# A change to a kernel

A Trainium2 kernel in Tile. Each change is traced through the code before it is run; then its result is given, and at the end why.

## The inputs

From the reference program:

~~~python
D_MODEL = 1024
BATCH = 1
SEQ = 1024
DEPTH = 2
N_MIXERS = 2
RMS_EPS = 1e-6
LN_EPS = 1e-5
GMLP_EXPAND = 2
GMLP_WIDTH = GMLP_EXPAND * D_MODEL
GMLP_CHUNK = 128
GMLP_GROUPS = 8
GMLP_GROUP_WIDTH = GMLP_WIDTH // GMLP_GROUPS
HEAD_DIM = 64
HEADS_PER_GROUP = D_MODEL // HEAD_DIM
DILATED_GROUPS = ((128, 1), (512, 4), (2048, 16))
N_DIL_GROUPS = len(DILATED_GROUPS)
ATTN_WIDTH = HEADS_PER_GROUP * HEAD_DIM
ATTN_BLOCK = 128
ROPE_THETA = 10000.0
N_A_LAYERS = (DEPTH + 1) // 2
N_B_LAYERS = DEPTH // 2
kernel_name = "hybrid_gmlp_dilated_attn_trunk"
_drawn_inputs = setup_inputs
def setup_inputs(seed: int = 0) -> dict:
    key = jax.random.key(seed)
    ks = jax.random.split(key, 12)
    D = D_MODEL
    x = jax.random.normal(ks[0], (BATCH, SEQ, D), jnp.float32)
    norm_pre = 1.0 + 0.05 * jax.random.normal(ks[1], (DEPTH, D), jnp.float32)
    norm_post = 1.0 + 0.05 * jax.random.normal(ks[2], (DEPTH, D), jnp.float32)
    a_w_in = jax.random.normal(ks[3], (N_A_LAYERS, D, 3 * GMLP_WIDTH), jnp.float32) * D ** -0.5
    a_ln_g = 1.0 + 0.05 * jax.random.normal(ks[4], (N_A_LAYERS, GMLP_WIDTH), jnp.float32)
    a_ln_b = 0.02 * jax.random.normal(ks[5], (N_A_LAYERS, GMLP_WIDTH), jnp.float32)
    a_w_s = jax.random.normal(ks[6], (N_A_LAYERS, GMLP_GROUPS, GMLP_CHUNK, GMLP_CHUNK), jnp.float32) * GMLP_CHUNK ** -0.5
    a_b_s = 1.0 + 0.1 * jax.random.normal(ks[7], (N_A_LAYERS, GMLP_GROUPS, GMLP_CHUNK), jnp.float32)
    a_w_out = jax.random.normal(ks[8], (N_A_LAYERS, GMLP_WIDTH, D), jnp.float32) * GMLP_WIDTH ** -0.5
    b_w_in = jax.random.normal(ks[9], (N_B_LAYERS, D, N_DIL_GROUPS * 3 * ATTN_WIDTH + ATTN_WIDTH), jnp.float32) * D ** -0.5
    b_w_out = jax.random.normal(ks[10], (N_B_LAYERS, ATTN_WIDTH, D), jnp.float32) * ATTN_WIDTH ** -0.5
    return {"x": x, "norm_pre": norm_pre, "norm_post": norm_post,
            "a_w_in": a_w_in, "a_ln_g": a_ln_g, "a_ln_b": a_ln_b, "a_w_s": a_w_s,
            "a_b_s": a_b_s, "a_w_out": a_w_out, "b_w_in": b_w_in, "b_w_out": b_w_out}
def setup_inputs(seed=0):
    import zlib
    import numpy as np
    out = dict(_drawn_inputs(seed))
    spreads = {}
    factors = {'a_ln_b': 5.168}
    for name, (base, spread) in spreads.items():
        noise = np.random.default_rng([zlib.crc32(name.encode()), seed]).standard_normal(out[name].shape)
        drawn = base * np.exp(spread * noise) if base else spread * noise
        out[name] = __import__('jax').numpy.asarray(drawn.astype(out[name].dtype))
    for name, factor in factors.items():
        out[name] = (out[name] * factor).astype(out[name].dtype)
    return out
~~~

## The kernel

This version passes the check below.

~~~python
from collections import deque
from contextlib import ExitStack
from itertools import chain
import concourse.bass as bass
import concourse.tile as tile
from concourse import mybir
from concourse._compat import with_exitstack
from concourse.masks import make_identity
F32 = mybir.dt.float32
F32R = mybir.dt.float32r
AF = mybir.ActivationFunctionType
ALU = mybir.AluOpType
P = 128
T = 1024
D = 1024
NT = T // P
NK = D // P
GW = 2048
NG = 8
HD = 64
RATE = 0.125
WAIT = 16
SOON = 300
SLOW = 4
RATE2 = 1.0
RATE3 = 0.16
RMS_EPS = 1e-6
LN_EPS = 1e-5
@with_exitstack
def trunk_kernel(
    ctx: ExitStack,
    tc: tile.TileContext,
    x: bass.AP,
    gpre: bass.AP,
    gpost: bass.AP,
    wv: bass.AP,
    wuz: bass.AP,
    lng: bass.AP,
    lnb: bass.AP,
    wst: bass.AP,
    bsp: bass.AP,
    woa: bass.AP,
    wb: bass.AP,
    wob: bass.AP,
    cosd: bass.AP,
    sind: bass.AP,
    maskd: bass.AP,
    mask2d: bass.AP,
    out: bass.AP,
):
    nc = tc.nc
    const = ctx.enter_context(tc.tile_pool(name="const", bufs=1))
    hpool = ctx.enter_context(tc.tile_pool(name="hpool", bufs=1))
    wp = ctx.enter_context(tc.tile_pool(name="wp", bufs=1))
    dram = ctx.enter_context(tc.tile_pool(name="dram", bufs=1, space=bass.MemoryType.DRAM))
    ps = ctx.enter_context(tc.tile_pool(name="ps", bufs=1, space=bass.MemoryType.PSUM))
    ident = const.tile([P, P], F32, name="ident")
    make_identity(nc, ident)
    nhalf = const.tile([P, 8], F32, name="nhalf")
    nc.vector.memset(nhalf, -0.5)
    x1d = dram.tile([T, D], F32, name="x1d")
    vd = [dram.tile([T, 256], F32, name=f"vd{g}") for g in range(NG)]
    yad = [dram.tile([P, T], F32, name=f"yad{c}") for c in range(16)]
    ybd = [dram.tile([P, T], F32, name=f"ybd{c}") for c in range(6)]
    od = [[[dram.tile([P, T], F32, name=f"od{q}_{pr}_{g}") for g in range(3)] for pr in range(2)] for q in range(4)]
    sd = [[dram.tile([T, 12], F32, name=f"sd{q}_{pr}") for pr in range(2)] for q in range(4)]
    wd = [[dram.tile([3, 2, T], F32, name=f"wd{q}_{pr}") for pr in range(2)] for q in range(4)]
    PSB = {"mm": 3, "s": 2, "t": 2, "o": 1}
    def psum(tag, shape, name):
        return ps.tile(shape, F32, tag=tag, bufs=PSB[tag], name=name)
    def mm3(pso, l_hi, l_lo, r_hi, r_lo, start, stop, chained=False):
        nc.tensor.matmul(out=pso, lhsT=l_hi, rhs=r_hi, start=start, stop=False, skip_group_check=chained)
        nc.tensor.matmul(out=pso, lhsT=l_hi, rhs=r_lo, start=False, stop=False, skip_group_check=chained)
        nc.tensor.matmul(out=pso, lhsT=l_lo, rhs=r_hi, start=False, stop=stop, skip_group_check=chained)
    def add(out, a, b, eng=None):
        (eng or nc.vector).tensor_tensor(out=out, in0=a, in1=b, op=ALU.add)
    def sub(out, a, b, eng=None):
        (eng or nc.vector).tensor_tensor(out=out, in0=a, in1=b, op=ALU.subtract)
    def mul(out, a, b, eng=None):
        (eng or nc.vector).tensor_tensor(out=out, in0=a, in1=b, op=ALU.mult)
    def split(hi, lo, src, lo_eng=None):
        nc.scalar.copy(out=hi, in_=src)
        sub(lo, src, hi.bitcast(F32), lo_eng)
    def rstd_of(pool, sq, name, given=None):
        ms = pool.tile([P, 1], F32, tag="ms", name=f"ms_{name}", bufs=4) if pool else given[:, 0:1]
        add(ms, sq[:, 0:1], sq[:, 1:2])
        nc.vector.tensor_scalar(out=ms, in0=ms, scalar1=1.0 / D, scalar2=RMS_EPS, op0=ALU.mult, op1=ALU.add)
        r = pool.tile([P, 1], F32, tag="rstd", name=f"rstd_{name}", bufs=4) if pool else given[:, 1:2]
        nc.gpsimd.tensor_tensor(out=r, in0=ms, in1=nhalf[:, 0:1], op=ALU.pow)
        return r
    def squares(pool, sq, dh, src, name, junk=None):
        if junk is None:
            junk = pool.tile([P, 512], F32, tag="junk", bufs=1, name=f"jk_{name}_{dh}")
        nc.scalar.activation(out=junk, in_=src, func=AF.Square, accum_out=sq[:, dh:dh + 1])
    def new_ops(name, which=range(1, 8), ops=None):
        his, los = ops or ({}, {})
        for i in which:
            his[i] = hpool.tile([P, 4, 512], F32R, tag=f"ohi{i}", name=f"{name}_hi{i}")
            los[i] = hpool.tile([P, 4, 512], F32R, tag=f"olo{i}", name=f"{name}_lo{i}")
        return his, los
    flip = [0]
    def put_op(ops, i, a, t, name):
        flip[0] ^= 1
        pt = psum("s" if flip[0] else "t", [P, 4, P], f"pt_{name}_{i}")
        for j in range(4):
            nc.tensor.transpose(out=pt[:, j, :], in_=a[:, j * P:(j + 1) * P], identity=ident)
        split(ops[0][i][:, :, t * P:(t + 1) * P], ops[1][i][:, :, t * P:(t + 1) * P], pt)
    def put_top(ops, h0, t, name):
        put_op(ops, 1, h0[:, 0:512], t, name)
        put_op(ops, 2, h0[:, 512:1024], t, name)
    def put_rest(pool, ops, h0, h1, t, name, first):
        a11, a12, a21, a22 = h0[:, 0:512], h0[:, 512:1024], h1[:, 0:512], h1[:, 512:1024]
        s1 = pool.tile([P, 512], F32, tag="sums", bufs=2, name=f"sums_{name}")
        add(s1, a21, a22)
        sub(a21, a11, a21, first)
        sub(a11, s1, a11, nc.gpsimd)
        sub(a12, a12, a11, nc.gpsimd)
        for i, a in ((4, a22), (5, s1), (7, a21), (6, a11), (3, a12)):
            put_op(ops, i, a, t, name)
    HALVES = (slice(0, 512), slice(512, 1024))
    def norm_rows(pool, h, xt, gb, name):
        sq = pool.tile([P, 2], F32, tag="sqn", name=f"sqn_{name}", bufs=4)
        for dh in range(2):
            squares(pool, sq, dh, xt[:, HALVES[dh]], name)
        r = rstd_of(pool, sq, name)
        for hs_ in HALVES:
            nc.vector.scalar_tensor_tensor(out=h[:, hs_], in0=xt[:, hs_], scalar=r, in1=gb[:, hs_], op0=ALU.mult, op1=ALU.mult)
    def wtile(pool, tag, shape, dt, name):
        return pool.tile(shape, dt, tag=tag, bufs=WBUF[id(pool)][tag], name=name)
    WBUF = {id(wp): {"wraw": 5, "wt": 3, "whi": 4, "wlo": 4}}
    class Right:
        def __init__(self, pool, src, shape, name):
            self.pool, self.src, self.shape, self.name = pool, src, shape, name
            self.b, self.raws, self.ops = {}, {}, {}
        def load(self):
            for j in (0, 2, 1, 3):
                self.b[j] = wtile(self.pool, "wraw", self.shape, F32, f"wb{j}_{self.name}")
                nc.sync.dma_start(out=self.b[j], in_=self.src(j))
        def only(self, i):
            j = {1: 0, 2: 2}[i]
            self.raws = {i: wtile(self.pool, "wraw", self.shape, F32, f"we{j}_{self.name}")}
            nc.sync.dma_start(out=self.raws[i], in_=self.src(j))
            self.get(i)
        def sums(self):
            b11, b12, b21, b22 = (self.b[j] for j in range(4))
            t1, t2, t4 = (wtile(self.pool, "wt", self.shape, F32, f"wt{j}_{self.name}") for j in (1, 2, 4))
            sub(t1, b12, b11, nc.gpsimd)
            sub(t2, b22, t1, nc.gpsimd)
            sub(b12, b22, b12, nc.gpsimd)
            sub(t4, b21, t2, nc.gpsimd)
            self.raws = {1: b11, 6: t2, 2: b21, 7: b12, 5: t1, 4: t4, 3: b22}
        def get(self, i):
            hi = wtile(self.pool, "whi", self.shape, F32R, f"whi{i}_{self.name}")
            lo = wtile(self.pool, "wlo", self.shape, F32R, f"wlo{i}_{self.name}")
            split(hi, lo, self.raws[i])
            self.ops[i] = (hi, lo)
    class Chunk:
        def __init__(self, name, tags, new, rights, product, consume, out=lambda th, ct: None, done=None, hooks=None):
            self.name, self.tags, self.new, self.rights = name, tags, new, rights
            self.product, self.consume, self.out, self.done = product, consume, out, done
            self.hooks = hooks or {}
            self.J = range(len(tags) // 3)
            self.loaded, self.ready = False, set()
        def load(self):
            if not self.loaded:
                self.loaded = True
                for w in self.rights:
                    w.load()
                for w in self.rights:
                    w.sums()
        def early(self, i):
            self.ready.add(i)
            for w in self.rights:
                w.only(i)
        def prep(self, i):
            if i not in self.ready:
                self.load()
                self.ready.add(i)
                for w in self.rights:
                    w.get(i)
        def banks(self, n):
            k = len(self.J)
            return [psum(t, [P, 512], f"p{n}{j}_{self.name}") for j, t in enumerate(self.tags[n * k:n * k + k])]
        def news(self, nm):
            return [self.new(f"{nm}_{j}_{self.name}") for j in self.J]
        def each(self, f, *lists):
            for j in self.J:
                f(*(x[j] for x in lists))
        def copied(self, nm, p):
            c = self.news(nm)
            self.each(lambda o, a: nc.scalar.copy(out=o, in_=a), c, p)
            return c
        def run(self, i):
            if i == 1:
                self.pb = self.banks(0)
            elif i == 2:
                self.pa = self.banks(1)
            elif i == 5:
                self.pc = self.banks(2)
            p = self.pa if i == 2 else self.pc if i in (5, 3) else self.pb
            yield from self.product(self, i, p, i in (1, 2, 5))
            if i == 1:
                self.s1 = self.copied("s1", p)
            elif i == 2:
                c = self.out(0, 0) or self.s1
                self.each(add, c, p, self.s1)
                self.consume(0, 0, c)
            elif i == 6:
                self.x1 = self.copied("x1", p)
            elif i == 7:
                x2 = self.copied("x2", p)
                c = self.out(1, 1) or x2
                self.each(add, c, self.pc, x2)
                self.consume(1, 1, c)
            elif i == 4:
                c = self.out(1, 0)
                if c:
                    self.each(lambda o, a: nc.scalar.copy(out=o, in_=a), c, p)
                self.consume(1, 0, c or p)
            elif i == 3:
                c = self.out(0, 1) or self.x1
                self.each(add, c, p, self.x1)
                self.consume(0, 1, c)
                if self.done:
                    self.done()
            if i in self.hooks:
                self.hooks[i]()
    def in_turn(chunks, early=False, banks=5):
        out, n = [], 0
        if early:
            a, b = chunks[:2]
            out = [(a, 1), (a, 2), (b, 1), (b, 2), (a, 6), (a, 5), (a, 7), (b, 6), (a, 4)]
            out += [(a, 3), (b, 5), (b, 7)] if banks == 3 else [(b, 5), (a, 3), (b, 7)]
            n = 2
        for c, last in zip(chunks[n:], [chunks[n - 1] if n else None, *chunks[n:]]):
            if banks == 3:
                out += [(c, 1), (last, 4), (last, 3), (c, 6), (c, 2), (c, 5), (c, 7)]
            else:
                out += [(c, 1), (last, 4), (c, 2), (last, 3), (c, 6), (c, 5), (c, 7)]
        out += [(chunks[-1], 4), (chunks[-1], 3)]
        return [(c, i) for c, i in out if c]
    def pipeline(tasks, ahead, then=()):
        full = [*tasks, *then]
        at = 0
        for n, (c, i) in enumerate(tasks):
            while at < min(len(full), n + ahead + 1):
                full[at][0].prep(full[at][1])
                at += 1
            for d, _ in full[at:at + 2]:
                d.load()
            yield from c.run(i)
    def proj_t(src, ops, new, name, consume, tags=("mm",) * 3, **more):
        w = Right(wp, lambda j: src[:, j], [P, 4, P], name)
        def product(chunk, i, pp, first):
            whi, wlo = w.ops[i]
            for k in range(4):
                mm3(pp[0], whi[:, k, :], wlo[:, k, :], ops[0][i][:, k, :], ops[1][i][:, k, :], first and k == 0, k == 3, True)
                yield
        if "out" in more:
            out = more.pop("out")
            more["out"] = lambda th, ct: [out(th, ct)]
        return Chunk(name, tags, new, [w], product, lambda th, ct, a: consume(th, ct, a[0]), **more)
    def run(gen):
        for _ in gen:
            pass
    actx = ExitStack()
    stp = actx.enter_context(tc.tile_pool(name="stp", bufs=1, reuse_waits="tile"))
    stats = stp.tile([P, NT, NG, 6], F32, name="stats")
    mv = stp.tile([P, NT, 2], F32, name="mv")
    lrs = stp.tile([P, NT], F32, name="lrs")
    lms = stp.tile([P, NT], F32, name="lms")
    aops = new_ops("a", (1, 2))
    with ExitStack() as vctx:
        vp = vctx.enter_context(tc.tile_pool(name="vp", bufs=1, reuse_waits="tile"))
        WBUF[id(vp)] = {"wraw": 4, "wt": 3, "whi": 3, "wlo": 3}
        sp = vctx.enter_context(tc.tile_pool(name="sp", bufs=1, reuse_waits="tile"))
        gb = sp.tile([P, D], F32, name="gb")
        row = {}
        a11 = sp.tile([P, 4, 512], F32, name="a11")
        def stand_in(tag, name):
            return hpool.tile([P, 4, 512], F32, tag=tag, name=name)
        a12, a21, a22 = stand_in("olo3", "a12"), stand_in("olo7", "a21"), stand_in("ohi3", "a22")
        kept = [[a11, a12], [a21, a22]]
        squared = stand_in("ohi6", "squared")
        def newv(n):
            return vp.tile([P, 512], F32, tag="vu", bufs=11, name=f"v_{n}")
        def fast(out, a, b, op):
            nc.vector.scalar_tensor_tensor(out=out, in0=a, scalar=1.0, in1=b, op0=ALU.mult, op1=op)
        def load_row(t):
            row[t] = sp.tile([P, D], F32, tag="row", bufs=4, name=f"row{t}")
            nc.sync.dma_start(out=row[t], in_=x[t * P:(t + 1) * P, :])
        def norm_row(t):
            sq = sp.tile([P, 2], F32, tag="sq", bufs=4, name=f"sqa_{t}")
            junk = squared[:, t % 2 * 2:t % 2 * 2 + 2, :].rearrange("p a b -> p (a b)")
            nc.scalar.activation(out=junk, in_=row[t], func=AF.Square, accum_out=sq[:, 0:1])
            nc.vector.tensor_scalar(out=sq[:, 0:1], in0=sq[:, 0:1], scalar1=1.0 / D, scalar2=RMS_EPS, op0=ALU.mult, op1=ALU.add)
            nc.gpsimd.tensor_tensor(out=sq[:, 1:2], in0=sq[:, 0:1], in1=nhalf[:, 0:1], op=ALU.pow)
            for hs_ in HALVES:
                nc.vector.scalar_tensor_tensor(out=row[t][:, hs_], in0=row[t][:, hs_], scalar=sq[:, 1:2], in1=gb[:, hs_], op0=ALU.mult, op1=ALU.mult)
        def turn_row(t):
            th, ts = t // 4, slice(t % 4 * P, t % 4 * P + P)
            for ch in range(2):
                pt = psum("t", [P, 4, P], f"pta_{t}_{ch}")
                for j in range(4):
                    nc.tensor.transpose(out=pt[:, j, :], in_=row[t][:, (4 * ch + j) * P:(4 * ch + j + 1) * P], identity=ident)
                if th == 0:
                    hi, lo = (aops[n][1 + ch][:, :, ts] for n in range(2))
                    nc.scalar.copy(out=hi, in_=pt)
                    fast(lo, pt, hi.bitcast(F32), ALU.subtract)
                nc.scalar.copy(out=kept[th][ch][:, :, ts], in_=pt)
        def put(i, src, eng=None):
            new_ops("a", (i,), aops)
            for j in range(4):
                hi, lo = aops[0][i][:, j, :], aops[1][i][:, j, :]
                nc.scalar.copy(out=hi, in_=src[:, j, :])
                if eng:
                    sub(lo, src[:, j, :], hi.bitcast(F32), eng)
                else:
                    fast(lo, src[:, j, :], hi.bitcast(F32), ALU.subtract)
        def v_weights(cv):
            return [Right(pool, lambda j, kh=kh: wv[cv, kh, :, j], [P, 2, 256], f"v{cv}{kh}") for kh, pool in enumerate((wp, vp))]
        def v_chunk(cv):
            wk = v_weights(cv)
            def product(chunk, i, pp, first):
                for j in range(2):
                    for jj in range(2):
                        ts = slice((2 * j + jj) * P, (2 * j + jj + 1) * P)
                        for k in range(4):
                            whi, wlo = wk[k // 2].ops[i]
                            mm3(pp[j][:, jj * 256:jj * 256 + 256], aops[0][i][:, k, ts], aops[1][i][:, k, ts], whi[:, k % 2, :], wlo[:, k % 2, :], first and jj == k == 0, k == 3, True)
                return ()
            def consume(th, nh, aps):
                g = 2 * cv + nh
                for j in range(2):
                    o = newv(f"c10_{j}_v{cv}") if (th, nh) == (1, 0) else aps[j]
                    nc.scalar.activation(out=o, in_=aps[j], func=AF.Gelu)
                    for jj in range(2):
                        t = 4 * th + 2 * j + jj
                        nc.vector.bn_stats(out=stats[:, t, g, :], in_=o[:, jj * 256:jj * 256 + 256])
                    r0 = (4 * th + 2 * j) * P
                    nc.sync.dma_start(out=vd[g][r0:r0 + 2 * P, :].rearrange("(b p) c -> p b c", p=P), in_=o.rearrange("p (b c) -> p b c", c=256))
            return Chunk(f"v{cv}", ("mm", "o" if cv % 2 else "mm", "s", "s", *(("s", "s") if cv == 1 else ("t", "t"))), newv, wk, product, consume)
        vs = [v_chunk(cv) for cv in range(4)]
        a, b, c, d = vs
        load_row(0)
        nc.sync.dma_start(out=gb, in_=gpre[0].partition_broadcast(P))
        a.early(1)
        load_row(1)
        load_row(2)
        b.early(1)
        load_row(3)
        for t in range(4):
            norm_row(t)
            turn_row(t)
        a.early(2)
        b.early(2)
        for t in range(4, NT):
            load_row(t)
        run(a.run(1))
        run(b.run(1))
        for t in range(4, NT):
            norm_row(t)
            turn_row(t)
        run(a.run(2))
        run(b.run(2))
        s1, s2, s3 = stand_in("ohi7", "s1"), stand_in("ohi4", "s2"), stand_in("olo4", "s3")
        def each(op, out, l, r):
            for j in range(4):
                fast(out[:, j, :], l[:, j, :], r[:, j, :], op)
        rest = [(a, 5), (a, 6), (a, 7), (b, 5), (b, 6), (a, 4), (a, 3), (b, 7), (c, 1), (b, 4), (b, 3)]
        rest += [(c, i) for i in (2, 6, 5, 7)]
        rest += [(d, 1), (c, 4), (d, 2), (c, 3)] + [(d, i) for i in (6, 5, 7, 4, 3)]
        a.prep(5)
        each(ALU.add, s1, a21, a22)
        put(5, s1)
        a.prep(6)
        each(ALU.subtract, s2, s1, a11)
        put(6, s2)
        each(ALU.subtract, s3, a11, a21)
        a.prep(7)
        put(7, s3)
        run(pipeline(rest[:2], 1, rest[2:]))
        each(ALU.subtract, a11, a12, s2)
        run(pipeline(rest[2:4], 1, rest[4:]))
        put(4, a22, nc.gpsimd)
        put(3, a11)
        run(pipeline(rest[4:], 1))
    for t in range(NT):
        nc.vector.bn_aggr(out=mv[:, t, :], in_=stats[:, t, :, :])
    nc.vector.tensor_scalar(out=lms, in0=mv[:, :, 1], scalar1=LN_EPS, scalar2=None, op0=ALU.add)
    nc.gpsimd.tensor_tensor(out=lrs, in0=lms, in1=nhalf, op=ALU.pow)
    yp = actx.enter_context(tc.tile_pool(name="yp", bufs=1, reuse_waits="tile"))
    with ExitStack() as uctx:
        ap = uctx.enter_context(tc.tile_pool(name="ap", bufs=1, reuse_waits="tile"))
        def newa(n):
            return ap.tile([P, 512], F32, tag="u", bufs=13, name=f"a_{n}")
        AT = ("mm", "t", "mm")
        def uz_chunks(g):
            us, got = {}, {}
            def fetch():
                v = ap.tile([P, NT, 256], F32, tag="v", bufs=2, name=f"v{g}")
                nc.sync.dma_start(out=v, in_=vd[g].rearrange("(b p) c -> p b c", p=P))
                lgb = ap.tile([P, 256], F32, tag="lgb", bufs=2, name=f"lgb{g}")
                lbb = ap.tile([P, 256], F32, tag="lbb", bufs=2, name=f"lbb{g}")
                nc.sync.dma_start(out=lgb, in_=lng[g].partition_broadcast(P))
                nc.sync.dma_start(out=lbb, in_=lnb[g].partition_broadcast(P))
                ws = ap.tile([P, P], F32, tag="ws", bufs=2, name=f"ws{g}")
                nc.sync.dma_start(out=ws, in_=wst[g])
                nc.gpsimd.affine_select(out=ws, in_=ws, pattern=[[1, P]], compare_op=ALU.is_ge, fill=0.0, base=0, channel_multiplier=-1)
                bb = ap.tile([P, P], F32, tag="bb", bufs=2, name=f"bb{g}")
                nc.sync.dma_start(out=bb, in_=bsp[g].partition_broadcast(P))
                got.update(v=v, lgb=lgb, lbb=lbb, ws=ws, bb=bb)
            def normalise():
                v = got["v"]
                for t in range(NT):
                    nc.vector.tensor_scalar(out=v[:, t, :], in0=v[:, t, :], scalar1=mv[:, t, 0:1], scalar2=lrs[:, t:t + 1], op0=ALU.subtract, op1=ALU.mult)
                mul(v, v, got["lgb"].unsqueeze(1).broadcast_to([P, NT, 256]))
                add(v, v, got["lbb"].unsqueeze(1).broadcast_to([P, NT, 256]))
            def u_out(th, ct, c):
                o = newa(f"u10_{g}") if (th, ct) == (1, 0) else c
                nc.scalar.activation(out=o, in_=c, func=AF.Gelu)
                us[th, ct] = o
            def z_out(th, ct, c):
                v, ws, bb = got["v"], got["ws"], got["bb"]
                sz = newa(f"z10_{g}") if (th, ct) == (1, 0) else c
                nc.scalar.activation(out=sz, in_=c, func=AF.Silu)
                psv = psum("s", [P, 4, P], f"psv_{g}_{ct}_{th}")
                for j in range(4):
                    nc.tensor.matmul(out=psv[:, j, :], lhsT=v[:, 4 * th + j, ct * P:ct * P + P], rhs=ws, start=True, stop=True)
                sv = newa(f"sv_{g}_{ct}_{th}")
                add(sv.rearrange("p (n t) -> p n t", t=P), psv, bb.unsqueeze(1).broadcast_to([P, 4, P]))
                mul(sz, sz, us[th, ct], nc.gpsimd)
                mul(sv, sv, sz)
                nc.sync.dma_start(out=yad[2 * g + ct][:, th * 512:th * 512 + 512], in_=sv)
            return [
                proj_t(wuz[2 * g], aops, newa, f"u{g}", u_out, AT, hooks={1: fetch, 6: normalise}),
                proj_t(wuz[2 * g + 1], aops, newa, f"z{g}", z_out, AT),
            ]
        run(pipeline(in_turn([c for g in range(NG) for c in uz_chunks(g)]), 3))
    WK = 9
    bops = new_ops("b")
    with ExitStack() as octx:
        op = octx.enter_context(tc.tile_pool(name="op", bufs=1, reuse_waits="tile"))
        gpb = op.tile([P, D], F32, name="gpb")
        nc.sync.dma_start(out=gpb, in_=gpost[0].partition_broadcast(P))
        g1b = op.tile([P, D], F32, name="g1b")
        nc.sync.dma_start(out=g1b, in_=gpre[1].partition_broadcast(P))
        yts, sq2, hs = {}, {}, {}
        turn = [0]
        def wout_unit(tiles, dh):
            nm = f"{dh}_{tiles[0]}_{len(tiles)}"
            ds_ = slice(dh * 512, dh * 512 + 512)
            h0, h1 = tiles[0] // 4, tiles[-1] // 4 + 1
            nt = len(tiles) // (h1 - h0)
            po = {}
            for t in tiles:
                turn[0] = (turn[0] + 1) % 4
                po[t] = psum("mm" if turn[0] else "o", [P, 512], f"po_{dh}_{t}")
                if t not in yts:
                    yts[t] = op.tile([P, D], F32, tag="wk", bufs=WK, name=f"yt_{t}")
                    sq2[t] = op.tile([P, 2], F32, tag="sq2", bufs=8, name=f"sq2_{t}")
            for c in range(16):
                wr = wtile(wp, "wraw", [P, 512], F32, f"wr_{nm}_{c}")
                nc.sync.dma_start(out=wr, in_=woa[c, dh])
                oh = wtile(wp, "whi", [P, 512], F32R, f"oh_{nm}_{c}")
                ol = wtile(wp, "wlo", [P, 512], F32R, f"ol_{nm}_{c}")
                split(oh, ol, wr)
                yr = yp.tile([P, h1 - h0, nt, P], F32, tag="yr", bufs=4, name=f"yr_{nm}_{c}")
                t0 = tiles[0] % 4 * P
                nc.sync.dma_start(out=yr.rearrange("p h n t -> p h (n t)"), in_=yad[c].rearrange("p (h t) -> p h t", h=2)[:, h0:h1, t0:t0 + nt * P])
                yh = yp.tile([P, len(tiles), P], F32R, tag="yh", bufs=3, name=f"yh_{nm}_{c}")
                yl = yp.tile([P, len(tiles), P], F32R, tag="yl", bufs=3, name=f"yl_{nm}_{c}")
                split(yh, yl, yr.rearrange("p h n t -> p (h n) t"))
                for n, t in enumerate(tiles):
                    mm3(po[t], yh[:, n, :], yl[:, n, :], oh, ol, c == 0, c == 15)
            for t in tiles:
                squares(op, sq2[t], dh, po[t], f"o{t}")
                mul(yts[t][:, ds_], po[t], gpb[:, ds_])
        def post(t):
            r = rstd_of(op, sq2[t], f"pa_{t}")
            xt = op.tile([P, D], F32, tag="wk", bufs=WK, name=f"xr_{t}")
            nc.sync.dma_start(out=xt, in_=x[t * P:(t + 1) * P, :])
            for hs_ in HALVES:
                nc.vector.scalar_tensor_tensor(out=xt[:, hs_], in0=yts[t][:, hs_], scalar=r, in1=xt[:, hs_], op0=ALU.mult, op1=ALU.add)
            nc.sync.dma_start(out=x1d[t * P:(t + 1) * P, :], in_=xt)
            norm_rows(op, yts[t], xt, g1b, f"b{t}")
            hs[t] = yts[t]
            if t < 4:
                put_top(bops, hs[t], t, f"b{t}")
            else:
                put_rest(op, bops, hs[t - 4], hs[t], t - 4, f"b{t - 4}", nc.vector)
        wout_unit((0, 1, 4, 5), 0)
        wout_unit((0, 1, 4, 5), 1)
        for t in (0, 4, 1, 5):
            post(t)
        wout_unit((2, 3, 6, 7), 0)
        wout_unit((2, 3), 1)
        post(2)
        post(3)
        wout_unit((6, 7), 1)
        post(6)
        post(7)
    actx.close()
    bctx = ExitStack()
    bp = bctx.enter_context(tc.tile_pool(name="bp", bufs=1, reuse_waits="tile"))
    def toks(a, g, b0, nb):
        if g == 0:
            return a[:, b0 * P:(b0 + nb) * P]
        if g == 1:
            n = b0 % 2
            return a.rearrange("p (l r) -> p r l", r=4)[:, b0 // 2, n * P:(n + nb) * P]
        return a.rearrange("p (l r) -> p r l", r=8)[:, b0, :]
    RUNS = (1, 4, 8)
    def by_token(a, g):
        return a if g == 0 else a.rearrange("p (l r) -> p r l", r=RUNS[g])
    def by_block(a, g):
        return a if g == 0 else a.rearrange("p (r l) -> p r l", r=RUNS[g])
    def block(a, g, b, prev=0):
        if g == 0:
            return a[:, (b - prev) * P:(b + 1) * P].rearrange("p (n l) -> p n l", l=P)
        if g == 1:
            return a.rearrange("p (n r l) -> p r n l", n=2, r=4)[:, b // 2, b % 2 - prev:b % 2 + 1, :]
        return a.rearrange("p (b n l) -> p b n l", b=8, n=1)[:, b]
    def half_of(a, g, th):
        if g == 2:
            return a.rearrange("p (b n l) -> p n b l", b=8, n=2)[:, th]
        return by_block(a[:, th * 512:th * 512 + 512], g)
    cos_t = bp.tile([P, T], F32, name="cos_t")
    sin_t = bp.tile([P, T], F32, name="sin_t")
    mask = bp.tile([P, 256], F32, name="mask")
    mask2 = bp.tile([P, P], F32, name="mask2")
    nc.sync.dma_start(out=cos_t, in_=cosd)
    nc.sync.dma_start(out=sin_t, in_=sind)
    nc.sync.dma_start(out=mask, in_=maskd)
    nc.sync.dma_start(out=mask2, in_=mask2d)
    def newb(n):
        return bp.tile([P, 512], F32, tag="u", bufs=9, name=f"b_{n}")
    def qk_tile(n):
        return bp.tile([P, T], F32, tag="qk", bufs=5, name=n)
    def v_tile(n):
        return bp.tile([P, D], F32, tag="V", bufs=2, name=n)
    VS, QK, SZ, TURN = {}, {}, {}, {}
    YL = {}
    def v_chunk(q, g):
        vts = {}
        def out(th, ct):
            if ct not in vts:
                vts[ct] = qk_tile(f"vt_{q}_{g}_{ct}")
            return vts[ct][:, th * 512:th * 512 + 512]
        def turned(pr):
            V = v_tile(f"V_{q}_{g}_{pr}").rearrange("p (b h d) -> p b h d", b=8, h=2)
            for b4 in range(2):
                pt = psum("t", [P, 4, P], f"pvt_{q}_{g}_{pr}_{b4}")
                for j in range(4):
                    nc.tensor.transpose(out=pt[:, j, :], in_=toks(vts[pr], g, 4 * b4 + j, 1), identity=ident)
                nc.scalar.copy(out=V[:, 4 * b4:4 * b4 + 4].rearrange("p j h d -> p j (h d)"), in_=pt)
            VS[q, g, pr] = V
            yield
        def done():
            TURN[q, g] = turned(1)
            later(turned(0), 4)
        return proj_t(wb[q * 10 + g * 3], bops, newb, f"bv{q}{g}", lambda th, ct, o: None, out=out, done=done)
    def qk_chunk(q, g, pr):
        nm = f"{q}_{g}_{pr}"
        got = {}
        def qk_out(th, xy, a):
            ts = slice(th * 512, th * 512 + 512)
            c = newb(f"c{xy}{th}_{nm}")
            mul(by_block(c, g), by_token(a, g), by_token(cos_t[:, ts], g))
            s_ = newb(f"s10_{nm}") if (th, xy) == (1, 0) else a
            mul(s_, a, sin_t[:, ts])
            got[th, xy] = (c, s_)
            if (th, 1 - xy) not in got:
                return
            if not QK.get((q, g, pr)):
                QK[q, g, pr] = (qk_tile(f"Q_{nm}"), qk_tile(f"K_{nm}"))
            Qt, Kt = QK[q, g, pr]
            xc, xs = got[th, 0]
            yc, ys = got[th, 1]
            sub(by_block(xc, g), by_block(xc, g), by_token(ys, g))
            add(by_block(yc, g), by_block(yc, g), by_token(xs, g))
            for i, (dst, o) in enumerate(((Qt, 0), (Qt, 64), (Kt, 0), (Kt, 64))):
                nc.sync.dma_start(out=half_of(dst[o:o + 32, :], g, th), in_=by_block(xc[32 * i:32 * i + 32, :], g))
                nc.sync.dma_start(out=half_of(dst[o + 32:o + 64, :], g, th), in_=by_block(yc[32 * i:32 * i + 32, :], g))
        def done():
            later(lambda: attention(q, g, pr), WAIT)
            if (q, g, pr) == (3, 2, 1):
                rate[0] = RATE3
        return proj_t(wb[q * 10 + g * 3 + 1 + pr], bops, newb, f"bqk{nm}", qk_out, done=done)
    def z_chunk(q):
        def z_out(th, ct, c):
            o = newb(f"z10_{q}") if (th, ct) == (1, 0) else c
            nc.scalar.activation(out=o, in_=c, func=AF.Silu)
            if q == 3:
                SZ[q, th, ct] = o
                return
            while (q, ct, th) not in merged:
                step_slow()
            y, kept = newb(f"y_{q}_{ct}_{th}"), ybd[2 * q + ct][:, HALVES[th]]
            nc.sync.dma_start(out=y, in_=kept)
            mul(o, o, y, nc.gpsimd)
            nc.sync.dma_start(out=kept, in_=o)
        return proj_t(wb[q * 10 + 9], bops, newb, f"bz{q}", z_out, hooks={2: lambda: prep(0), 7: lambda: prep(1)} if q == 3 else None)
    merged, through = set(), set()
    slow = deque()
    class Unit:
        def __init__(self, att, u):
            self.q, self.g, self.pr, self.st = att
            self.n = 4 if self.g == 2 else 2
            self.b, self.last = self.n * u, self.n * u + self.n == 8
            self.nm = f"{self.q}_{self.g}_{self.pr}_{u}"
            self.lone = self.g == 2
            if self.lone:
                self.use = [[j] for j in range(4)]
            else:
                self.use = [[2 * j + kk for kk in range(0 if self.prev(self.b + j) else 1, 2)] for j in range(2)]
            self.first = self.use[0][0]
        def prev(self, b):
            return (self.g == 0 and b > 0) or (self.g == 1 and b % 2 == 1)
        def scores(self):
            Qt, Kt = QK[self.q, self.g, self.pr]
            pss = [psum("s", [P, 512], f"s_{self.nm}_{hh}") for hh in range(2)]
            for j, use in enumerate(self.use):
                b, cs = self.b + j, slice(use[0] * P, use[-1] * P + P)
                for hh in range(2):
                    hs_ = slice(64 * hh, 64 * hh + 64)
                    q_ = block(Qt[hs_, :], self.g, b)
                    k_ = block(Kt[hs_, :], self.g, b, len(use) - 1)
                    nc.tensor.matmul(out=pss[hh][:, cs].rearrange("p (n l) -> p n l", l=k_.shape[2]), lhsT=q_, rhs=k_, start=True, stop=True)
            self.S = [bp.tile([P, 512], F32, tag="St", bufs=2, name=f"St_{self.nm}_{hh}") for hh in range(2)]
            with tc.high_priority(SOON):
                for j, use in enumerate(self.use):
                    cs = slice(use[0] * P, use[-1] * P + P)
                    mk = mask2 if self.lone else mask[:, use[0] % 2 * P:256]
                    for hh in range(2):
                        m, z = (self.st[:, self.b + j, hh, i:i + 1] for i in range(2))
                        nc.vector.tensor_tensor_reduce(
                            out=self.S[hh][:, cs], in0=pss[hh][:, cs], in1=mk, scale=-0.125, scalar=3.0e38,
                            op0=ALU.add, op1=ALU.min, accum_out=m)
                        nc.scalar.activation(out=self.S[hh][:, cs], in_=self.S[hh][:, cs], func=AF.Exp, scale=-1.0, bias=m, accum_out=z)
            if self.last:
                self.stats_out()
        def stats_out(self):
            sv, ws, to = self.st.rearrange("p b h s -> p b (h s)"), slice(4 * self.g, 4 * self.g + 4), sd[self.q][self.pr]
            if self.g == 0:
                nc.sync.dma_start(out=to.rearrange("(b i) w -> i b w", i=P)[:, :, ws], in_=sv)
            elif self.g == 1:
                for n in range(2):
                    nc.sync.dma_start(
                        out=to.rearrange("(n i r) w -> n i r w", i=P, r=4)[n, :, :, ws],
                        in_=sv.rearrange("p (r n) w -> n p r w", n=2)[n])
            else:
                nc.sync.dma_start(out=to.rearrange("(i b) w -> i b w", b=8)[:, :, ws], in_=sv)
        def transp(self):
            self.PT = bp.tile([P, 2, 4, P], F32, tag="PT", bufs=2, name=f"PT_{self.nm}")
            pT = [psum("t", [P, 4, P], f"pT_{self.nm}_{hh}") for hh in range(2)]
            for hh in range(2):
                for use in self.use:
                    for k in use:
                        nc.tensor.transpose(out=pT[hh][:, k, :], in_=self.S[hh][:, k * P:k * P + P], identity=ident)
                with tc.high_priority(SOON):
                    nc.scalar.copy(out=self.PT[:, hh, self.first:], in_=pT[hh][:, self.first:])
        def values(self):
            V, w = VS[self.q, self.g, self.pr], self.n * P
            po = psum("o", [P, w], f"po_{self.nm}")
            if self.lone:
                todo = [(self.b + j, j, 1, j * P) for j in range(4)]
            else:
                todo = [(self.b, 1, 2, 0), (self.b + 1, 3, 1, P)]
                if self.first == 0:
                    todo.insert(0, (self.b - 1, 0, 1, 0))
            for n, (kb, k, m, o) in enumerate(todo):
                for hh in range(2):
                    nc.tensor.matmul(
                        out=po[64 * hh:64 * hh + 64, o:o + m * P], lhsT=V[:, kb, hh, :], rhs=self.PT[:, hh, k:k + m, :].rearrange("p k i -> p (k i)"),
                        start=n == 0, stop=n == len(todo) - 1, skip_group_check=True)
            oT = bp.tile([P, 512], F32, tag="oT", bufs=1, name=f"oT_{self.nm}")[:, 0:w]
            with tc.high_priority(SOON):
                nc.scalar.copy(out=oT, in_=po)
            nc.sync.dma_start(out=od[self.q][self.pr][self.g][:, self.b * P:self.b * P + w], in_=oT)
            if self.last:
                through.add((self.q, self.g, self.pr))
            if self.last and self.g == 2 and self.q < 3:
                slow.append(merge(self.q, self.pr))
    def attention(q, g, pr):
        st = bp.tile([P, 8, 2, 2], F32, tag="st", bufs=2, name=f"st_{q}_{g}_{pr}")
        units = [Unit((q, g, pr, st), u) for u in range(2 if g == 2 else 4)]
        return units[:2] + [TURN.pop((q, g))] + units[2:] if pr == 0 else units
    going = [None, None]
    def attend(unit):
        if going[0]:
            going[0].transp()
        if going[1]:
            going[1].values()
        if unit:
            unit.scores()
        going[:] = [unit, going[0]]
    def merge(q, pr, last=False):
        c, nm = 2 * q + pr, f"{q}_{pr}"
        if last:
            os_ = [qk_tile(f"mo_{nm}_{g}") for g in range(3 - pr)] + [v_tile(f"mo_{nm}_2")] * pr
            for g in range(3):
                nc.sync.dma_start(out=os_[g], in_=od[q][pr][g])
            yield
        mg = bp.tile([P, 8, 12], F32, tag="mg", bufs=1, name=f"mg_{nm}")
        nc.sync.dma_start(out=mg, in_=sd[q][pr].rearrange("(b i) w -> i b w", i=P))
        yield
        yield
        mv_ = mg.rearrange("p b (g h s) -> p b g h s", g=3, h=2)
        nmx, sm = mv_[:, :, :, :, 0], mv_[:, :, :, :, 1]
        e = bp.tile([P, 3, 2, 8], F32, tag="e", bufs=1, name=f"e_{nm}")
        eg = [e[:, g].rearrange("p h b -> p b h") for g in range(3)]
        nc.vector.tensor_tensor(out=eg[1], in0=nmx[:, :, 0], in1=nmx[:, :, 1], op=ALU.min)
        nc.vector.tensor_tensor(out=eg[0], in0=eg[1], in1=nmx[:, :, 2], op=ALU.min)
        for g in (2, 1, 0):
            sub(eg[g], eg[0], nmx[:, :, g])
        nc.scalar.activation(out=e, in_=e, func=AF.Exp)
        for g in range(3):
            mul(sm[:, :, g], sm[:, :, g], eg[g])
        total = sm[:, :, 0]
        add(total, total, sm[:, :, 1])
        add(total, total, sm[:, :, 2])
        nc.vector.reciprocal(out=total, in_=total)
        for g in range(3):
            mul(eg[g], eg[g], total)
        yield
        if not last:
            yield
            yield
            yield
        wt_ = psum("t", [P, P], f"wT_{nm}")
        nc.tensor.transpose(out=wt_[0:48, :], in_=e.rearrange("p g h b -> p (g h b)"), identity=ident)
        wT = bp.tile([P, 512], F32, tag="oT", bufs=1, name=f"wTs_{nm}")[0:48, 0:P]
        nc.scalar.copy(out=wT, in_=wt_[0:48, :])
        nc.sync.dma_start(out=wd[q][pr].rearrange("g h (b i) -> (g h b) i", i=P), in_=wT)
        yield
        def load(th, g):
            o = bp.tile([P, 512], F32, tag="mo", bufs=2, name=f"mo_{nm}_{th}_{g}")
            w = bp.tile([P, 512], F32, tag="mw", bufs=2, name=f"mw_{nm}_{th}_{g}")
            src = od[q][pr][g]
            if g == 0:
                nc.sync.dma_start(out=o, in_=src[:, HALVES[th]])
            elif g == 1:
                nc.sync.dma_start(out=o.rearrange("p (r i) -> p r i", r=4), in_=src.rearrange("p (r n i) -> n p r i", r=4, n=2)[th])
            else:
                nc.sync.dma_start(out=o.rearrange("p (b i) -> p b i", b=8), in_=src.rearrange("p (b n i) -> n p b i", b=8, n=2)[th])
            for h in range(2):
                nc.sync.dma_start(out=w[64 * h:64 * h + 64, :], in_=wd[q][pr][g, h, HALVES[th]].partition_broadcast(64))
            return o, w
        def weighted(g, ow):
            o, w = ow
            wv_ = w.rearrange("p (i r) -> p i r", r=RUNS[g])
            mul(wv_, o.rearrange("p (r i) -> p i r", r=RUNS[g]), wv_)
            return w
        if last:
            def whole(tag):
                return bp.tile([P, D], F32, tag=tag, bufs=2, name=f"mw_{tag}_{nm}")
            wide = [whole("V"), None, cos_t] if pr == 0 else [sin_t, whole("PT"), whole("PT")]
            ws_ = [[w[:, hs_] for hs_ in HALVES] if w is not None else
                   [bp.tile([P, 512], F32, tag="mo", bufs=2, name=f"mwh_{nm}_{th}") for th in range(2)] for w in wide]
            def spread(g, h, cols, tile_, hs_):
                nc.sync.dma_start(out=tile_[64 * h:64 * h + 64, cols], in_=wd[q][pr][g, h, hs_].partition_broadcast(64))
            for g in range(3):
                for h in range(2):
                    if (pr, g) == (0, 1):
                        for th in range(2):
                            spread(g, h, slice(0, 512), ws_[g][th], HALVES[th])
                    else:
                        spread(g, h, slice(0, D), wide[g], slice(0, D))
            yield
            for th in range(2):
                ows = []
                for g in range(3):
                    wv_ = ws_[g][th].rearrange("p (i r) -> p i r", r=RUNS[g])
                    ov = os_[g].rearrange("p (r n i) -> p n r i", n=2, r=RUNS[g])[:, th] if g else os_[0][:, HALVES[th]].unsqueeze(1)
                    mul(wv_, ov.rearrange("p r i -> p i r"), wv_)
                    ows.append(ws_[g][th])
                add(ows[0], ows[0], ows[1])
                add(ows[0], ows[0], ows[2])
                sz = SZ[q, th, pr]
                mul(sz, ows[0], sz)
                split(YL[c][:, 0, HALVES[th]], YL[c][:, 1, HALVES[th]], sz)
                yield
            return
        for th in range(2):
            ow0, ow1 = load(th, 0), load(th, 1)
            yield
            acc = ow0[0]
            mul(acc, acc, ow0[1])
            ow2 = load(th, 2)
            add(acc, acc, weighted(1, ow1))
            yield
            add(acc, acc, weighted(2, ow2))
            nc.sync.dma_start(out=ybd[c][:, HALVES[th]], in_=acc)
            merged.add((q, pr, th))
            yield
    side = deque()
    credit, rate = [0.5], [RATE]
    now = [0]
    def later(work, wait=0):
        side.append((now[0] + wait, work))
    def step_side(force=False):
        while side:
            at, work = side[0]
            if at > now[0] and not force:
                return False
            if isinstance(work, Unit):
                side.popleft()
                attend(work)
                return True
            if callable(work):
                side.popleft()
                side.extendleft((at, w) for w in reversed(work()))
                continue
            try:
                next(work)
                return True
            except StopIteration:
                side.popleft()
        if force and any(going):
            attend(None)
            return True
        return False
    def step_slow():
        while slow:
            try:
                next(slow[0])
                return
            except StopIteration:
                slow.popleft()
    def drive(gen):
        for _ in gen:
            now[0] += 1
            if now[0] % SLOW == 0:
                step_slow()
            credit[0] = min(credit[0] + rate[0], 2.0)
            if credit[0] >= 1.0:
                credit[0] -= 1.0
                step_side()
    htags = [f"o{w}{i}" for i in (6, 2, 5, 7, 4, 3) for w in ("hi", "lo")]
    WO = []
    def wo_tile(c, his, los):
        WO.append((his, los))
        for dh in range(2):
            wr = wtile(wp, "wraw", [P, 512], F32, f"bwr_{c}_{dh}")
            nc.sync.dma_start(out=wr, in_=wob[c, dh])
            split(his[dh], los[dh], wr)
    def prep(c):
        YL[c] = hpool.tile([P, 2, T], F32R, tag=htags[2 * c], name=f"yl{c}")
        w = hpool.tile([P, 2, D], F32R, tag=htags[2 * c + 1], name=f"wo{c}")
        wo_tile(c, *([w[:, i, hs_] for hs_ in HALVES] for i in range(2)))
        for th in range(2):
            yr = wtile(wp, "wt", [P, 512], F32, f"byr_{c}_{th}")
            nc.sync.dma_start(out=yr, in_=ybd[c][:, HALVES[th]])
            split(YL[c][:, 0, HALVES[th]], YL[c][:, 1, HALVES[th]], yr, nc.gpsimd)
    chunks = []
    for q in range(4):
        for g in range(3):
            chunks += [v_chunk(q, g), qk_chunk(q, g, 0), qk_chunk(q, g, 1)]
            if 0 < q < 3 and g == 1:
                chunks.append(z_chunk(q - 1))
    chunks += [z_chunk(2), z_chunk(3)]
    tasks = in_turn(chunks, True, 3)
    run(pipeline(tasks[:4], 3, tasks[4:]))
    with tc.manual_schedule(engines={mybir.EngineType.PE}):
        drive(pipeline(tasks[4:], 3))
    for c in (6, 7):
        YL[c] = hpool.tile([P, 2, T], F32R, tag=("ohi1", "olo1")[c - 6], name=f"yl{c}")
    while slow:
        step_slow()
    part = [(t, dh) for t in range(NT) for dh in range(2)]
    PO = {}
    def out_mm(t, dh, cs, tag):
        if (t, dh) not in PO:
            PO[t, dh] = psum(tag, [P, 512], f"bpo_{t}_{dh}")
        tsl = slice(t * P, (t + 1) * P)
        for c in cs:
            mm3(PO[t, dh], YL[c][:, 0, tsl], YL[c][:, 1, tsl], WO[c][0][dh], WO[c][1][dh], c == 0, c == 7)
    def fill():
        for c in range(6):
            if c < 4:
                prep(c + 2)
            for n in range(3):
                out_mm(*part[n], [c], "mm")
                yield
        while step_side(True):
            pass
        for c in (6, 7):
            wo_tile(c, *([wtile(wp, t_, [P, 512], F32R, f"{t_}o{c}{dh}") for dh in range(2)] for t_ in ("whi", "wlo")))
        for n, tag in ((3, "s"), (4, "s"), (5, "o"), (6, "t"), (7, "t")):
            for c in range(6):
                out_mm(*part[n], [c], tag)
                yield
    def ending():
        m = merge(3, 0, True)
        while step_side(True):
            if (3, 2, 0) in through:
                next(m, None)
            yield
        yield from m
        yield from merge(3, 1, True)
    rest = ending()
    for n, _ in enumerate(fill()):
        if (n + 1) * RATE2 // 1 > n * RATE2 // 1:
            next(rest, None)
    run(rest)
    gqb = [bp.tile([P, 2, 256], F32, tag="St", bufs=2, name=f"gqb{dh}").rearrange("p a b -> p (a b)") for dh in range(2)]
    for dh in range(2):
        nc.sync.dma_start(out=gqb[dh], in_=gpost[1, HALVES[dh]].partition_broadcast(P))
    small = bp.tile([P, NT, 4], F32, tag="mg", bufs=1, name="small")
    for t in range(NT):
        tsl = slice(t * P, (t + 1) * P)
        xt = qk_tile(f"bxr_{t}")
        nc.sync.dma_start(out=xt, in_=x1d[tsl, :])
        yt = [newb(f"byt_{t}_{dh}") for dh in range(2)]
        sq = small[:, t, 0:2]
        for dh in range(2):
            out_mm(t, dh, range(6 if (t, dh) in PO else 0, 8), "mm")
            squares(bp, sq, dh, PO[t, dh], f"bo{t}", bp.tile([P, 512], F32, tag="mo", bufs=2, name=f"jk_{t}_{dh}"))
            mul(yt[dh], PO[t, dh], gqb[dh])
        r = rstd_of(None, sq, f"pb_{t}", small[:, t, 2:4])
        for dh, hs_ in enumerate(HALVES):
            nc.vector.scalar_tensor_tensor(out=xt[:, hs_], in0=yt[dh], scalar=r, in1=xt[:, hs_], op0=ALU.mult, op1=ALU.add)
            nc.sync.dma_start(out=out[tsl, hs_], in_=xt[:, hs_])
    bctx.close()
def _consts(np):
    inv = (1.0 / (np.float32(10000.0) ** (np.arange(0, HD, 2, dtype=np.float32) / np.float32(HD)))).astype(np.float32)
    ang = (np.arange(T, dtype=np.float32)[:, None] * inv[None, :]).astype(np.float32)
    cos = np.ascontiguousarray(np.tile(np.cos(ang).astype(np.float32).T, (4, 1)))
    sin = np.ascontiguousarray(np.tile(np.sin(ang).astype(np.float32).T, (4, 1)))
    neg = np.float32(-1.0e30)
    i = np.arange(P)[:, None]
    j = np.arange(2 * P)[None, :]
    rel = P + i - j
    mask = np.where((rel >= 0) & (rel <= P), np.float32(0.0), neg).astype(np.float32)
    j2 = np.arange(P)[None, :]
    mask2 = np.where((i % 2 == j2 % 2) & (j2 <= i), np.float32(0.0), neg).astype(np.float32)
    return cos, sin, mask, mask2
def kernel(x, norm_pre, norm_post, a_w_in, a_ln_g, a_ln_b, a_w_s, a_b_s, a_w_out, b_w_in, b_w_out):
    import numpy as np
    import concourse.bacc as _bacc
    from concourse.bass_utils import run_bass_kernel_spmd as _run
    c = np.ascontiguousarray
    xs = c(np.asarray(x)[0])
    def blocks(w, n):
        return w.reshape(2, 4, P, 2, n).transpose(2, 0, 3, 1, 4).reshape(P, 4, 4, n)
    aw = np.asarray(a_w_in)[0]
    wv = np.stack([blocks(aw[:, GW + 512 * i:GW + 512 * i + 512], 256) for i in range(4)])
    wv = wv.reshape(4, P, 4, 2, 2, 256).transpose(0, 3, 1, 2, 4, 5)
    wuz = np.stack([blocks(aw[:, o + 256 * g:o + 256 * g + 256], P) for g in range(NG) for o in (0, 2 * GW)])
    wst = c(np.asarray(a_w_s)[0].transpose(0, 2, 1))
    woa = np.asarray(a_w_out)[0].reshape(16, P, 2, 512).transpose(0, 2, 1, 3)
    bw = np.asarray(b_w_in)[0]
    cols = []
    for q in range(4):
        for g in range(3):
            b0 = g * 3072
            cols.append(b0 + 2048 + q * 256 + np.arange(256))
            for pr in range(2):
                hA = (4 * q + 2 * pr) * HD
                hB = hA + HD
                r32 = np.arange(32)
                base = [b0 + hA, b0 + hB, b0 + 1024 + hA, b0 + 1024 + hB]
                cols.append(np.concatenate([o + r32 for o in base] + [o + 32 + r32 for o in base]))
        cols.append(9216 + q * 256 + np.arange(256))
    wb = np.stack([blocks(bw[:, cc], P) for cc in cols])
    wob = np.asarray(b_w_out)[0].reshape(8, P, 2, 512).transpose(0, 2, 1, 3)
    cos, sin, mask, mask2 = _consts(np)
    ins = [
        ("x", xs),
        ("gpre", c(np.asarray(norm_pre))),
        ("gpost", c(np.asarray(norm_post))),
        ("wv", c(wv)),
        ("wuz", c(wuz)),
        ("lng", c(np.asarray(a_ln_g)[0].reshape(NG, 256))),
        ("lnb", c(np.asarray(a_ln_b)[0].reshape(NG, 256))),
        ("wst", wst),
        ("bsp", c(np.asarray(a_b_s)[0])),
        ("woa", c(woa)),
        ("wb", c(wb)),
        ("wob", c(wob)),
        ("cosd", cos),
        ("sind", sin),
        ("maskd", mask),
        ("mask2d", mask2),
    ]
    nc = _bacc.Bacc("TRN2", target_bir_lowering=False, num_devices=1, dynamic_dma_scratch_size=1024)
    arrays, args = {}, []
    for name, a in ins:
        arrays[f"in_{name}_dram"] = a
        args.append(nc.dram_tensor(f"in_{name}_dram", a.shape, mybir.dt.from_np(a.dtype), kind="ExternalInput").ap())
    args.append(nc.dram_tensor("out_0_dram", (T, D), F32, kind="ExternalOutput").ap())
    with tile.TileContext(nc) as tc:
        trunk_kernel(tc, *args)
    r = _run(nc, [arrays], core_ids=[0])
    return r.results[0]["out_0_dram"].reshape(1, T, D)
~~~

## The check

Each version is built for the chip and then run in the instruction-level simulator with its race detector on. The run must end, and the outputs must be finite and agree with the reference within bounds. A version can fail by a data race, a semaphore race, a deadlock, NaN or inf, wrong values, a read of memory that it has not written, or a refusal by the build. The simulator fills memory that was never written with NaN and refuses most reads of bytes that still belong to an earlier tile. Tile gives a tile its slot at its first write; tiles of one tag take their slots in the order in which the code first writes them, while other ready work may be reordered; a deadlock over slots is found when the kernel is built.

## Change 1, to the kernel above

~~~diff
--- before.py
+++ after.py
@@ -18,7 +18,7 @@
 GW = 2048
 NG = 8
 HD = 64
-RATE = 0.125
+RATE = 0.127
 WAIT = 16
 SOON = 300
 SLOW = 4
@@ -795,7 +795,7 @@
             merged.add((q, pr, th))
             yield
     side = deque()
-    credit, rate = [0.5], [RATE]
+    credit, rate = [0.75], [RATE]
     now = [0]
     def later(work, wait=0):
         side.append((now[0] + wait, work))
~~~

### Trace

1. The hunks.
- `RATE` goes from 0.125 to 0.127; it is read only by `rate = [RATE]`.
- `credit` starts at 0.75, not 0.5. Both feed `drive`, which decides at which tick `step_side()` emits attention work. No shape or pool size changes. The emission order changes, among others, for tags qk (5), V (2), St, PT, st (2 each), oT (1) and PSUM s, t, o.

2. Ticks. `product` yields 4 times per task, so a chunk gives 28 ticks. There are 36 + 2 + 2 = 40 chunks, 280 tasks; `drive` runs 276 tasks, 1104 ticks. With banks == 3, `(c,3)` of chunk k is task 7k+9 for k ≥ 1, so `done` runs at now = 28k+24. Chunk 0 finishes at now = 24. Credit is spent at every call, even when `step_side` returns False.

3. Call times. Old: 0.5 + n/8 gives calls at 4, 12, 20, ..., that is 8m−4. New: call m falls at ceil((m−0.75)/0.127): 2, 10, 18, 26, 34, 42, 50, 58, 66, 73, 81, 89, 97, 105, 113, 121, 128. The gap is 8 or 7, about 3.56 calls per chunk against 3.5.

4. Demand per group. `turned(0)` takes 1 call, and its StopIteration falls through in the next call. For g = 0, 1: 1 + 4 + 1 (TURN) + 4 = 10 calls; for g = 2: 1 + 2 + 1 + 2 = 6. Three chunks supply 10.5 old and 10.67 new, so the queue is mostly gated by `wait`.

5. First group, new. turned(0) is ready at 28 and runs at 34 (old 28). attention(0,0,0) is ready at 52+16 = 68: units at 73, 81, TURN 89, units 97, 105 (old 68 to 100). attention(0,0,1), ready at 96, runs 113, 121, 128, 136 (old 108 to 132). The new schedule lags about 5 ticks here. Chunk 3's turned(0), ready at 112, runs at call 19 = 144 (old 140).

6. Does the lag overrun the five qk slots? Allocation order: vt0, vt1 (chunk 0), Q/K(0,0,0), Q/K(0,0,1), vt(0,1), and so on. Allocation n reuses a slot freed among the earlier ones, and the reader freeing it must precede the PE work that depends on the new write, since PE order is fixed by `manual_schedule`.
- Q/K of chunk k are created at the second consume of one half. Order is (c,2)→(0,0), (c,7)→(1,1), (c,4)→(1,0), so creation is at (c,4), now = 28k+20.
- Chunk 2 at 76: live are vt1, Q, K of chunk 1; vt0 was freed at 34. Two more make 5. Fits.
- Chunk 3: `out(0,0)` at (c,2), task 21−7+11: the block of chunk k starts at task 7k−2, so (c,2) is task 7k+2, ending at now = 28k−4 = 80. Live: vt1 (until 89), two Q/K pairs = 5. The sixth waits on vt1. In the old code TURN ran at 84, also after 80, so this wait already existed.

7. Can that wait close a cycle? The `add` into vt is on VectorE and reads bank pa. PE blocks when an mm bank is requested whose release depends on it. pa of chunk 3 is next reused by `banks(0)` of chunk 4 at (c,1), starting at now = 28·4−24 = 88. TURN's transposes come at tick 89, after the first k-step of (4,1). Mm tiles are first written in the order pb, pa, pc. At 88 pb3 is live until (3,4), pc3 until (3,3), both emitted after (4,1). So pb4 needs pa3's slot.
- pa3 is released by the `add` emitted at 80.
- That add needs a qk slot. Live holders: vt1 (freed by TURN at 89), Q/K(0,0,0) (last scores at 105), Q/K(0,0,1) (136).
- TURN's transposes sit on PE behind the first `mm3` of (4,1), emitted as tick 89's yield precedes `step_side`. The Trainium skill, TensorE page, states matmuls start and end in program order, and a transpose is a matmul.
The cycle closes: mm3 → bank pa3 → add → qk slot → TURN transposes → mm3.

8. Cross-check with the old code. TURN at 84 lies after tasks ending at 84, before the matmuls of (4,1) that precede tick 89, so it passes. vt1 of chunk 3, allocated at (c,7), now = 88, needs Q(0,0,0), freed at 100; it blocks the add reading pc3, whose slot is needed only at (4,2), starting at 104. Consistent with passing, margin 4. New: last scores at 105, again one tick late, a second cycle.

9. Index check: 12 tasks precede chunk 2's block, 7·2−2 = 12; task j ends at now = 4(j−3). Task 26, (4,1), starts at 88. Call 9: 0.75 + 66·0.127 = 9.13, at 65 9.005. So call 9 is at 65, not 66: 8.25/0.127 = 64.96. Still below 68. Call 10: 72.8 → 73; call 12: 88.6 → 89; call 14: 104.3 → 105. The finding stands.

10. Weighing. The slot cycle follows from emission order alone, before any value or race matters. The forecast is a deadlock found at build.

Verdict before the run: it deadlocks (chance of passing: 6 in 100).

### Result

The version deadlocked.

~~~text
DeadlockException: Deadlock detected!
Tile vt_0_1_1_8093 (needed by I-8094, InstTensorTensor from kernel.py::76) is waiting for a slot of tag 'qk' of pool 'bp' (bufs=5); all of that tag's slots are held by K_0_0_0_7734, K_0_0_1_7925, Q_0_0_0_7733, Q_0_0_1_7924, vt_0_1_0_8043.
Tile wb3_bqk0_1_1_8178 (needed by I-8179, InstDMACopy from kernel.py::138) is waiting for a slot of tag 'wraw' of pool 'wp' (bufs=5); all of that tag's slots are held by wb0_bqk0_1_1_8172, wb1_bqk0_1_0_7944, wb1_bqk0_1_1_8176, wb2_bqk0_1_1_8174, wb3_bqk0_1_0_7946.
Tile whi7_bqk0_1_0_8240 (needed by I-8242, InstTensorCopy from kernel.py::82) is waiting for a slot of tag 'whi' of pool 'wp' (bufs=4); all of that tag's slots are held by whi2_bqk0_1_0_8151, whi3_bv01_8075, whi5_bqk0_1_0_8168, whi6_bqk0_1_0_8095.
If the tiles on a line above must be live at the same time, raise bufs= for their tag or give some of them another tag.
  line 993, in kernel: with tile.TileContext(nc) as tc:
~~~

## Trying a fix

On tag `qk`, `vt_0_1_1` waits for `Q_0_0_0` or another of its five holders. Its first write is the `add` after task (v01, 7), which reads bank `pc`; task (v01, 3) accumulates into that bank, so its matmuls wait for the `add`. `drive` emits them at ticks 97 to 100. The queue opens at 44 + 16 = 60. Old calls put `TURN` at 76 and the last scores of attention (0,0,0) at 92. New calls run 65, 73, 81, 89, 97, and at 97 the matmul comes first: the cycle closes. Step 8 names this tile and slot but times them wrongly. The changed `credit` start moved the phase, and `drive` pays for calls that find nothing ready. One repair is to stop idle calls from delaying ready work; charging only for emitted work keeps both new numbers.

~~~diff
--- before.py
+++ after.py
@@ -835,7 +835,6 @@
                 step_slow()
             credit[0] = min(credit[0] + rate[0], 2.0)
-            if credit[0] >= 1.0:
+            if credit[0] >= 1.0 and step_side():
                 credit[0] -= 1.0
-                step_side()
     htags = [f"o{w}{i}" for i in (6, 2, 5, 7, 4, 3) for w in ("hi", "lo")]
     WO = []
~~~

Credit is capped at 2.0, so units run at 60 and 61, `TURN` at 68 and the last two units at 76 and 84, before tick 97. With more starting credit, a higher rate and no idle charge, no side item should come later than in the passing kernel. The queue order and pool sizes stay. The risk is attention work on neighbouring ticks, or merges placed earlier, meeting a slot of `t`, `oT` or `St`; their producers are all emitted earlier, so passing is likely. Chance of passing: 88 in 100.

The patched version passed the check.

The patched version passed; it was not run on a chip. That bears out the cycle at ticks 96 to 97, but not the forecast that no side item comes later than before, which rests on counting. The patch cures the fault and keeps both new numbers. The start of 0.75 no longer has an effect: nothing is ready before tick 28, and with no idle charge the credit reaches the cap of 2.0 before then from 0.5 as well. The bound itself is still met only by count, with the last scores at 84 against 96; nothing enforces it. The patch gives up the even spacing: units can follow on neighbouring ticks. The loop `while (q, ct, th) not in merged` also depends on pacing and could be guarded.

## Why change 1 failed

`manual_schedule` keeps TensorE in emission order, so the scores that free a `qk` slot must be emitted before the first matmul that waits on the blocked write. That matmul is the first `mm3` of (3,3), because the product accumulates again into `self.pc`, which the blocked `add` reads. Nothing in the code stated this bound; calls at 8m−4 met it, 92 against 96, by phase alone.

On a chip. The build stops while the instructions are being ordered, so no program exists and nothing reaches a chip.

The trace in hindsight. Right outcome, wrong first cause; step 8's second cycle names the stuck tile.
- Step 2: "7k+9", "28k+24"; true 7k+7, 28k+16.
- Step 3: call 9 at "66"; true 65, as step 9 corrects.
- Step 5: "52+16 = 68"; true 60, TURN at 81, last unit 97 (old 60 to 92). `attention(0,0,1)` "ready at 96"; true 88, units at 105, 113, 121, 128 (old 100 to 124). Chunk 3's `turned(0)` "ready at 112", run at "144 (old 140)"; true 104, run at 136 (old 132).
- Step 6: "28k+20"; true 28k+12. "task 21−7+11" makes 25, while (3,2) is task 23, as the same line's 7k+2 gives. "Chunk 2 at 76"; true 68. "until 89"; true 81. Old TURN "at 84" (repeated in step 8); true 76, before 80, so "this wait already existed" is false.
- Step 7: "freed by TURN at 89"; true 81, before 88. The last scores at "105" and "136"; true 97 and 128. The message shows `vt_0_1_0` holding a slot, so this first cycle did not arise.
- Step 8: "freed at 100"; true 92. "needed only at (4,2), starting at 104"; (3,3) rewrites `pc` at 96. "last scores at 105"; true 97.
- Step 9: "Still below 68"; the gate is 60, so call 65 runs the first unit.

To carry over. When a pacing constant moves side work within a fixed TensorE order, recount the task indices from the list-building code. Then check that, for each write that needs a slot, the last reader of at least one tile holding such a slot is emitted before the first matmul that waits on the blocked write, including a later accumulation into the PSUM tile that the write reads.
